# A change to a kernel

A Trainium2 kernel in raw Bass. Each change is traced through the code before it is run; then its result is given, and at the end why.

## The inputs

From the reference program:

~~~python
D_MODEL = 1024
BATCH = 1
SEQ = 256
DEPTH = 1
N_HEADS = 8
HEAD_DIM = 64
ATTN_WIDTH = N_HEADS * HEAD_DIM
IDX_HEADS = 8
IDX_DIM = 64
TOPK_MAX = 256
Q_BLOCK = 128
CONV_CH = 512
CONV_WIDTH = 31
D_FF = -(-8 * D_MODEL // (3 * 256)) * 256
N_MOD = 6
EPS = 1e-6
CHUNK = 64
N_MEM = 256
ROPE_THETA = 10000.0
NEG = -1e30
A_HEADS = 4
A_DK = 64
A_DV = 2 * A_DK
A_QK_W = A_HEADS * 2 * A_DK
A_WIDTH = A_HEADS * A_DV
B_HEADS = 8
B_DH = 64
B_WIDTH = B_HEADS * B_DH
B_LEFT_CHUNKS = 8
B_MAX_REL = 256
X_HEADS = 4
X_DH = D_MODEL // X_HEADS
D_FF_2 = -(-(8 * D_MODEL) // (3 * 256)) * 256
OFF_QA = 0
OFF_KA = OFF_QA + A_QK_W
OFF_VA = OFF_KA + A_QK_W
OFF_QB = OFF_VA + A_WIDTH
OFF_KB = OFF_QB + B_WIDTH
OFF_VB = OFF_KB + B_WIDTH
OFF_GA = OFF_VB + B_WIDTH
OFF_GB = OFF_GA + D_MODEL
IN_COLS = OFF_GB + D_MODEL
_drawn_inputs = setup_inputs
def setup_inputs(seed=0):
    out = dict(first_inputs(seed))
    for name, value in second_inputs(seed + 1).items():
        if name != "x":
            out[name + "_2"] = value
    return out
def setup_inputs(seed=0):
    import zlib
    import numpy as np
    out = dict(_drawn_inputs(seed))
    spreads = {}
    factors = {'norm_mix_g': 4.509,
     'b_dw': 6.16,
     'conv_ln_g': 8.0,
     'conv_ln_b': 8.0,
     'norm_ffn_g': 7.095,
     'lam_q1_2': 8.0,
     'lam_k1_2': 3.133,
     'rel_bias_2': 7.682,
     'norm_cross_g_2': 8.0,
     'norm_mem_g_2': 7.19,
     'lam_q2_2': 3.784,
     'lam_k2_2': 2.764,
     'norm_ffn_g_2': 8.0}
    for name, (base, spread) in spreads.items():
        noise = np.random.default_rng([zlib.crc32(name.encode()), seed]).standard_normal(out[name].shape)
        drawn = base * np.exp(spread * noise) if base else spread * noise
        out[name] = __import__('jax').numpy.asarray(drawn.astype(out[name].dtype))
    for name, factor in factors.items():
        out[name] = (out[name] * factor).astype(out[name].dtype)
    return out
~~~

## The kernel

This version passes the check below. Parts that the changes do not touch are left out, as marked.

~~~python
from contextlib import ExitStack
import concourse.bass as bass
from concourse import mybir
from concourse.alu_op_type import AluOpType as ALU
F32 = mybir.dt.float32
F32R = mybir.dt.float32r
ACT = mybir.ActivationFunctionType
AX_X = mybir.AxisListType.X
P = 128
SEQ = 256
TT = SEQ // P
D = 1024
# ... lines 13 to 19 left out
HEADS, DH = 8, 64
# ... lines 21 to 23 left out
CG = 4
# ... lines 25 to 33 left out
E_QA, E_KA, E_VA, E_QB, E_KB, E_VB, E_GA, E_GB = 0, 512, 1024, 1536, 2048, 2560, 3072, 4096
# ... lines 35 to 37 left out
IN2_COLS = (E_QB, E_KB, E_QA, E_KA, E_VB)
def constants(np):
    parts = {}
    i = np.arange(P)
    parts["ident"] = np.eye(P)
    parts["ones"] = np.ones((P, P))
    parts["half"] = np.full((P, KD), -0.5)
    parts["mean512"] = np.full((P, P), 1.0 / 512)
    rel = i[None, :] - i[:, None]
    parts["rel"] = np.concatenate([rel - P, rel], 1) * 8.0
    parts["causal"] = np.concatenate([np.zeros((P, P)), np.where(rel <= 0, 0.0, NEG)], 1)
    late = (i[None, :] // 64) > (i[:, None] // 64)
    parts["chunk"] = np.concatenate([np.zeros((P, P)), np.where(late, -8e30, 0.0)], 1)
# ... lines 51 to 55 left out
    at, n = {}, 0
    for name, a in parts.items():
        at[name] = (n, n + a.shape[1])
# ... lines 59 to 93 left out
    return max(q for q in range(p) if not native(q) and split_count(q) == split_count(p) - RING) + 1
N_H1, N_H2, N_FINAL1, N_M2, N_CR, N_F2, N_FINAL2 = range(7)
F_OF = {N_H1: 0, N_H2: 1, N_M2: 2, N_CR: 3, N_F2: 4}
V_MIX, V_FFN, V_MIX2, V_CROSS, V_MEM, V_FFN2, V_CLG, V_CLB, V_BDW, V_SUB, V_ADA = \
    0, 8, 16, 24, 32, 40, 48, 52, 56, 60, 61
V_ROWS = V_ADA + 48
FILL = (2,) + (1,) * 14 + (0,)
ADA_AT = (0, 1, 2, 7, 8, 9, 10, 11)
MIXED = (("h", E_VA), ("k", W), ("h", E_GA), ("h", E_GA + W), ("h", E_GB), ("h", E_GB + W), ("v", 0))
# ... lines 103 to 109 stand in the diff
LATE_TILES = {11: 1, 12: 1, 13: 1, 14: 1, 15: 3}
def filled(n, fill=FILL):
    return sum(fill[:max(n, 0)])
def build(nc, a, out):
    import numpy as np
    table, cols = constants(np)
    const_dram = nc.inline_tensor(table, name="shape_constants")
    cursor = [16512]
    def region(nbytes):
        at = cursor[0]
        cursor[0] += (nbytes + 31) // 32 * 32
        return at
    def sb(name, shape, dtype=F32, at=None):
        n = 4
        for s in shape[1:]:
            n *= s
        return nc.alloc_sbuf_tensor_at(name, shape, dtype, offset=region(n) if at is None else at)
# ... lines 127 to 132 left out
    z_at = region(2 * KF * SEQ * 4)
# ... lines 134 to 138 left out
    f_at = region(KD * SEQ * 4)
    f_h1 = sb("feature_rows_early", [P, KD, SEQ], at=f_at)
    mem_hi = sb("mem_hi", [P, KD, SEQ], F32R, at=f_at)
    m_at = region(KD * SEQ * 4)
    mem_lo = sb("mem_lo", [P, KD, SEQ], F32R, at=m_at)
    ada_start += [sb("ada_start4", [P, BLK], at=m_at), sb("ada_start5", [P, BLK], at=f_at)]
    g_at = region(2 * D * 4)
# ... lines 146 to 151 left out
    def C(name, lo=0, hi=None):
        c0, c1 = cols[name]
        return const[:, c0 + lo:(c1 if hi is None else c0 + hi)]
    ident, ones, mean512 = C("ident"), C("ones"), C("mean512")
# ... lines 156 to 163 left out
    wi_s = sb("index_weights", [P, TT, HEADS])
    lam = sb("lambda_parts", [P, 4, 64])
    kiT = sb("kiT", [P, SEQ])
    u_at = region(24576)
# ... lines 168 to 176 left out
    conv_in = sb("conv_in", [P, CG, PAD + SEQ], at=u_at + 14336)
    conv_out = sb("conv_out", [P, CG, SEQ], at=u_at + 14336 + 4576)
    conv_sq = sb("conv_sq", [P, CG, SEQ], at=u_at + 8192)
    qaT = sb("qaT", [P, CG, SEQ], at=u_at)
    kaT = sb("kaT", [P, CG, SEQ], at=u_at + 4096)
    qbT = sb("qbT", [P, CG, SEQ], at=u_at + 8192)
    kbT = sb("kbT", [P, CG, SEQ], at=u_at + 12288)
    rel_rows = sb("rel_bias_rows", [P, HEADS, SEQ], at=u_at + 16384)
    mem_rows = sb("mem_rows", [P, TT, D], at=u_at + 16384)
# ... lines 186 to 198 stand in the diff
    conv_lo = sb("conv_lo", [P, CG, SEQ], F32R, at=z_at + (IN1 + C_QI) * 4)
    ff_act = sb("silu_rows", [P, TT, GW], at=w_at)
    ff_hid = sb("hidden_rows", [P, TT, GW], at=w_at + 2048)
    tmp_rows = sb("tmp_rows", [P, TT, W], at=w_at + 4096)
    assert cursor[0] <= 229344, cursor[0]
    y_rows = z[:, :, C_V:C_V + W]
    y2_rows = z[:, :, W:2 * W]
    k_rows = mem_v = z[:, :, E_QB:E_QB + D]
    merged = z[:, :, 0:D]
    bank = [nc.alloc_psum_tensor(f"bank{i}", [P, W], F32) for i in range(8)]
# ... lines 209 to 231 left out
    sem = Named()
    FAMILIES = [("attention", ("a1_", "b_", "d_", "x_"),
                 {n: (16, 16, 8, 8) for n in ("scores", "turned", "pT", "pv")}
# ... lines 235 to 248 left out
    def after(tag, name, value):
        _, tags, counts = family(tag)
        base = sum(counts[name][:tags.index(tag)]) if name in counts else 0
        return event(tag, name), base + value
# ... lines 253 to 266 left out
        if n == 11:
            return ada_tail[:]
        if n == 10 or 16 <= n < 20:
            return ada_start[4 + n % 2][:]
        return ada_late[n % 2][:] if 12 <= n < 16 else ada_raw[:, n % 2, :]
    def ada_signal(n):
        return (ada_start_landed[n], 16) if n < 8 else (ada_landed[n % 2], 16 * ((n - 8) // 2 + 1))
    def pe_tiles(n):
# ... lines 275 to 281 stand in the diff
    @block.sync
    def _(sp):
        sp.dma_start(c_cols[:], a["c"].rearrange("o (k p) -> p (o k)", p=P), allow_slow_non_contiguous=True).then_inc(sem["c_landed"], 16)
        early = cols["half"][1]
        sp.dma_start(const[:, 0:early], const_dram[:, 0:early]).then_inc(sem["const_landed"], 16)
        rows = [("norm_mix_g", V_MIX, 8), ("norm_ffn_g", V_FFN, 8), ("norm_mix_g_2", V_MIX2, 8),
                ("norm_cross_g_2", V_CROSS, 8), ("norm_mem_g_2", V_MEM, 8), ("norm_ffn_g_2", V_FFN2, 8),
                ("conv_ln_g", V_CLG, 4), ("conv_ln_b", V_CLB, 4), ("b_dw", V_BDW, 4), ("subln_g_2", V_SUB, 1),
# ... lines 290 to 295 left out
        def load(b, src, wide=None, i=0, step=0):
# ... lines 297 to 305 left out
            elif wide == "pair":
# ... lines 307 to 338 left out
        def load_ff(b, win, wout):
            for j in range(2):
                load(b + j, pair_src(win, 4 * j, 0), "pair")
            with sp.Fori(0, 5) as i:
                for j in range(4):
                    load(b + 2 + j, pair_src(win, 4 * (j % 2), i * 2 + (1 + j // 2)), "pair", i, 8)
# ... lines 345 to 357 left out
        src = bass.AP(tensor=rb.tensor, offset=rb.offset + 1 + P, ap=[[1, P], [2 * SEQ + 1, HEADS], [1, SEQ]])
        sp.dma_start(rel_rows[:], src).then_inc(sem["rel_landed"], 16)
# ... lines 360 to 388 left out
    def _(pool):
# ... lines 390 to 405 left out
        def rstd(n):
            pool.wait_ge(nt["mean"], n + 1)
            pool.tensor_tensor(stat[:, 4:6], stat[:, 2:4], C("half", 0, 2), ALU.pow).then_inc(nt["rstd"], 1)
# ... lines 409 to 429 left out
        pool.tensor_tensor(stat[:, 62:64], stat[:, 60:62], C("half", 0, TT), ALU.pow).then_inc(sem["ln_rstd"], 1)
# ... lines 431 to 435 left out
        pool.tensor_tensor(stat[:, 52:54], stat[:, 50:52], C("half", 0, TT), ALU.pow).then_inc(sem["mem_rstd"], 1)
# ... lines 437 to 439 left out
        pool.tensor_tensor(stat[:, 24:32], stat[:, 16:24], C("half", 0, 8), ALU.pow).then_inc(sem["sub_rstd"], 1)
        rstd(N_CR)
        rstd(N_F2)
        for t in range(TT):
            pool.wait_ge(sem["final2_mean"], t + 1)
            pool.tensor_tensor(stat[:, 6 + t:7 + t], stat[:, 4 + t:5 + t], C("half", 0, 1), ALU.pow)\
                .then_inc(sem["final2_rstd"], 1)
    @block.tensor
    def _(pe):
# ... lines 449 to 453 left out
        def piece(p, u, j, n, i=0, kbase=0, norm=None, ready=None, hidden=None, pair=None, counted=True, free=None,
                  hi=a_hi, lo=a_lo, freed_by=None):
            if native(p):
                b, half = block_of(p)
# ... lines 458 to 469 left out
            for t in range(TT):
                if j == 0 and freed_by is not None:
                    pe.wait_ge(*freed_by)
                elif j == 0 and u >= 2 and hidden is None:
                    pe.wait_ge(acc_free[t], (u - (pair is None) if free is None else free) + i * 2)
                for kk in range(2):
                    kt = 2 * j + kk
                    ps = bank[2 * (u % 2 if pair is None else pair) + t][:]
                    if native(p):
                        w = raw[:, b % RAW, half * PIECE + kk * W:half * PIECE + (kk + 1) * W]
# ... lines 480 to 488 left out
        def turn(n, src):
            for g in range(4):
# ... lines 491 to 493 left out
                for kk in range(2):
                    kt = 2 * g + kk
                    for t in range(TT):
                        last = pe.transpose(bank[4 + g][:, kk * SEQ + t * P:kk * SEQ + (t + 1) * P],
                                            src[:, t, kt * P:(kt + 1) * P], ident)
                last.then_inc(nt["turned"], 1)
        def turn_x(ready, parts=((0, 0, KD), (1, 0, KD))):
            for t, k0, k1 in parts:
                pe.wait_ge(*ready(t, k1))
                for kt in range(k0, k1):
                    last = pe.transpose(bank[4 + kt // 2][:, (kt % 2) * SEQ + t * P:(kt % 2) * SEQ + (t + 1) * P],
                                        x[:, t, kt * P:(kt + 1) * P], ident)
                    if t == TT - 1 and kt % 2:
                        last.then_inc(nt["turned"], 1)
        def hold(n, b):
            for _ in range(n):
                pe.matmul(bank[b][:, 0:SEQ], ident, const[:, 0:SEQ], start=True, stop=True)
        def turn4(b0, src_cols, src, done, n=CG):
            for g in range((n + 1) // 2):
                for kk in range(min(2, n - 2 * g)):
                    c = src_cols + (2 * g + kk) * P
                    for t in range(TT):
                        last = pe.transpose(bank[b0 + g][:, kk * SEQ + t * P:kk * SEQ + (t + 1) * P],
                                            src[:, t, c:c + P], ident)
# ... lines 518 to 540 left out
        pe.transpose(bank[3][:, 0:V_ROWS], vec_rows[0:V_ROWS, :], ident[0:V_ROWS, 0:V_ROWS])
        for g in range(CG):
            last = pe.transpose(bank[3][:, P + g * TAPS:P + (g + 1) * TAPS], tap_rows[:, g * P:(g + 1) * P],
                                ident[0:TAPS, 0:TAPS])
# ... lines 545 to 582 left out
        LOGITS = [(t, h) for t in range(TT) for h in range(HEADS)]
        def logits(n0, n1):
            for n in range(n0, n1):
                t, h = LOGITS[n]
                keys = P * (t + 1)
                if n >= 2:
                    pe.wait_ge(sem["relu_done"], n - 1)
                half = slice(64 * (h % 2), 64 * (h % 2) + 64)
                pe.matmul(bank[4 + n % 2][:, 0:keys], qiT[half, h // 2, t * P:(t + 1) * P], kiT[half, 0:keys],
# ... lines 592 to 595 left out
        for s in range(1, 6):
            for j in range(4):
                piece(P_IN1 + 4 * s + j, U_IN1 + s, j, 4)
                if (s, j) == (1, 2):
                    for t in range(TT):
                        pe.wait_ge(acc_free[t], U_SMALL + 1)
                        last = pe.transpose(bank[4][:, t * HEADS:(t + 1) * HEADS], kiT[DH:SMALL, t * P:(t + 1) * P],
                                            ident[DH:SMALL, DH:SMALL])
# ... lines 604 to 628 left out
                elif (s, j) == (4, 1):
                    logits(11, 13)
                    evicted(3)
                    pe.wait_ge(sem["mod_copied"], 3)
                    turn4(6, C_Q, z, sem["q_turned"])
                    logits(13, 14)
                elif (s, j) == (4, 2):
                    logits(14, 16)
                elif (s, j) == (5, 0):
# ... lines 638 to 657 stand in the diff
            def values(n):
                h, t = STEPS[n]
                pe.wait_ge(*after(tag, "pT", n + 1))
                for kt in range(t + 1):
                    last = pe.matmul(bank[pv_banks + t][:, h * DH:(h + 1) * DH], pT[:, n % 2, kt, :],
                                     z[:, kt, v_cols + h * DH:v_cols + (h + 1) * DH],
                                     start=(kt == 0), stop=(kt == t))
                last.then_inc(event(tag, "pv"), 1)
# ... lines 666 to 673 stand in the diff
            if tag == "a1_":
                hold(2, 7)
            values(len(STEPS) - 1)
        def gate_pieces(n):
            for j in range(max(filled(n), 2), filled(n + 1)):
                piece(P_IN1 + 24 + j, U_IN1 + 6 + j // 4, j % 4, 4, pair=1)
        def ln_mean():
            pe.wait_ge(sem["conv_done"], CG * TAPS)
            pe.wait_ge(sem["shapes_landed"], 16)
# ... lines 683 to 695 left out
        def last_modulation(scores):
            scores(0)
            scores(1)
            piece(P_IN1 + 24, U_IN1 + 6, 0, 4, pair=1, free=U_IN1 + 5)
            evicted(5)
            piece(P_IN1 + 25, U_IN1 + 6, 1, 4, pair=1)
# ... lines 702 to 704 left out
        attention("a1_", qT, kT, C_V, 0, gate_pieces, last_modulation)
# ... lines 706 to 708 left out
        def turn_merged(tag, half):
            pe.wait_ge(*after(tag, "merged", TT * (half + 1)))
            for g in (2 * half, 2 * half + 1):
                for kk in range(2):
                    kt = 2 * g + kk
                    for t in range(TT):
                        last = pe.transpose(bank[4 + g][:, kk * SEQ + t * P:kk * SEQ + (t + 1) * P],
                                            z[:, t, kt * P:(kt + 1) * P], ident)
# ... lines 717 to 722 left out
        pe.wait_ge(*after("a1_", "max", 16))
# ... lines 724 to 775 left out
        def feed_forward(p, u, norm, tag, gate_slot=None, last_one=False):
            def turn_hidden(s, wait, i=0):
                pe.wait_ge(*after(tag, "hidden", wait + i * 4))
                for kk in range(2):
                    for t in range(TT):
                        last = pe.transpose(bank[4 + s % 2][:, kk * SEQ + t * P:kk * SEQ + (t + 1) * P],
                                            ff_hid[:, t, kk * P:(kk + 1) * P], ident)
# ... lines 783 to 812 left out
            for kt in range(2, split):
                if kt == 5 and not last_one:
                    pe.wait_ge(*after(tag, "hidden_lo", NSLAB_FF))
                    pe.wait_ge(sem["mem_landed"], 16)
                    for g in range(4):
                        for kk in range(2):
                            c = 2 * g + kk
                            for t in range(TT):
                                last = pe.transpose(bank[4 + g][:, kk * SEQ + t * P:kk * SEQ + (t + 1) * P],
                                                    mem_rows[:, t, c * P:(c + 1) * P], ident)
# ... lines 823 to 851 left out
        for j in range(3):
            piece(P_IN2 + 8 + j, U_IN2 + 2, j, 4)
            if j == 0:
# ... lines 855 to 857 left out
                turn4(4, E_QB, z, sem["t2"])
                turn4(6, E_KB, z, sem["t2"])
        piece(P_IN2 + 11, U_IN2 + 2, 3, 4)
        slab(P_IN2 + 12, U_IN2 + 3)
        for j in range(3):
            piece(P_IN2 + 16 + j, U_IN2 + 4, j, 4)
            if j == 0:
                pe.wait_ge(sem["t2_copied_act"], 2)
                pe.wait_ge(sem["t2_copied_dve"], 2)
                pe.wait_ge(sem["rope_sum"], TT)
                turn4(6, E_QA, z, sem["t2"])
        def last_input_piece(scores):
            scores(0)
# ... lines 871 to 876 stand in the diff
                  free=U_IN2 + 4 if j < 4 else None)
# ... lines 878 to 893 stand in the diff
            keys = P * (t + 1)
            for c in range(2):
                m = 2 * n + c
                if m >= len(D_BANKS):
                    pe.wait_ge(*after("d_", "max", m - len(D_BANKS) + 1))
                half = slice(64 * c, 64 * c + 64)
                last = pe.matmul(bank[D_BANKS[m % len(D_BANKS)]][:, 0:keys], qaT[half, h, t * P:(t + 1) * P],
                                 kaT[half, h, 0:keys], start=True, stop=True)
            last.then_inc(event("d_", "scores"), 1)
        def d_turn(n):
# ... lines 904 to 907 left out
            for kt in range(t + 1):
                last = pe.transpose(bank[6][:, kt * P:(kt + 1) * P], p_work[:, n % 2, 0, kt * P:(kt + 1) * P], ident)
            last.then_inc(event("d_", "turned"), 1)
        def d_values(n):
            h, t = DS[n]
            pe.wait_ge(*after("d_", "pT", n + 1))
            for kt in range(t + 1):
                last = pe.matmul(bank[t][:, h * P:(h + 1) * P], pT[:, n % 2, kt, :],
                                 z[:, kt, E_VA + h * P:E_VA + (h + 1) * P], start=(kt == 0), stop=(kt == t))
# ... lines 917 to 923 stand in the diff
        for n in range(len(DS)):
            if n:
                mixed_step(16 + n)
            d_turn(n)
            if n + 2 < len(DS):
                d_scores(n + 2)
            if n == 1:
                pe.wait_ge(sem["yb"], TT)
# ... lines 932 to 946 left out
        def value_piece(j):
            piece(P_V1 + j + 4 * (j // 2), U_V1, j, 4, hi=mem_hi, lo=mem_lo, pair=0, free=U_OUT2 + 1)
        def turn_q(half, b):
            for g in range(2):
                for kk in range(2):
                    kt = 4 * half + 2 * g + kk
                    for t in range(TT):
                        last = pe.transpose(bank[b + g][:, kk * SEQ + t * P:kk * SEQ + (t + 1) * P],
                                            qx_rows[:, t, kt * P:(kt + 1) * P], ident)
# ... lines 956 to 958 left out
        for j in range(4):
            piece(P_CQ + j, U_CQ, j, 4, norm=N_CR, pair=1, free=U_OUT2 + 2)
# ... lines 961 to 968 left out
        def x_scores(n):
# ... lines 970 to 978 left out
            last.then_inc(event("x_", "scores"), 1)
        def x_turn(n):
# ... lines 981 to 983 left out
            for kt in range(TT):
                last = pe.transpose(bank[6 + n % 2][:, kt * P:(kt + 1) * P], p_work[:, n % 2, 0, kt * P:(kt + 1) * P], ident)
# ... lines 986 to 993 left out
        for j in range(4):
            piece(P_CQ1 + j, U_CQ1, j, 4, pair=1, free=U_CQ + 1)
# ... lines 996 to 1014 left out
    def _(act):
        def conv(p, n=1, i=0):
            for q in range(p, p + n):
                if native(q):
                    continue
                b, half = block_of(q)
# ... lines 1021 to 1027 left out
                act.activation(w_hi[:, slot, 0:m], raw[:, b % RAW, half * PIECE:half * PIECE + m], ACT.Copy)\
# ... lines 1029 to 1039 left out
        def rows1(n, src, dst):
            act.wait_ge(nt["rstd"], n + 1)
            act.wait_ge(nt["sumsq"], TT * (n + 1))
            act.activation(dst[:, 1, :], src[:, 1, :], ACT.Copy, scale=stat[:, 5:6]).then_inc(nt["rows1"], 1)
        def features(n, f, gain, shift, first=None):
# ... lines 1045 to 1052 left out
            def rounded(g):
                act.wait_ge(nt["feat_dve" if g % 2 else "feat_act"], 2 * fi + g // 2 + 1)
                act.activation(a_hi[:, 2 * g:2 * g + 2, :], f[:, 2 * g:2 * g + 2, :], ACT.Copy).then_inc(nt["hi"], 1)
# ... lines 1056 to 1058 left out
            for g in range(1, 4):
                rounded(g)
                if first is not None:
                    conv(first + g)
        def features_x(n, gain):
            fi = F_OF[n]
            for g in range(4):
                act.wait_ge(nt["turned"], 4 * fi + g + 1)
                for kk in range(2):
                    kt = 2 * g + kk
                    last = act.activation(a_hi[:, kt, :], bank[4 + g][:, kk * SEQ:(kk + 1) * SEQ], ACT.Copy,
                                          scale=gain[:, kt:kt + 1])
                last.then_inc(nt["hi"], 1)
        def copy_pair(done, n, dst, b, copied):
            act.wait_ge(done, n)
            act.activation(dst, two(b), ACT.Copy).then_inc(copied, 1)
# ... lines 1075 to 1082 left out
        def slab_out(p, u, c, func, i=0, pair=None, scaled=False):
            for t in range(TT):
# ... lines 1085 to 1088 left out
                act.activation(z[:, t, bass.ds(i * (2 * W) + c, W)] if not isinstance(i, int) else z[:, t, c:c + W],
                               bank[2 * (u % 2 if pair is None else pair) + t][:], func,
                               scale=stat[:, 4 + t:5 + t] if scaled else 1.0).then_inc(acc_free[t], 1)
        def softmax_exp(tag, n):
            h, t = STEPS[n]
            keys = P * (t + 1)
# ... lines 1095 to 1097 left out
            act.activation(p_work[:, n % 2, 0, 0:keys], s_work[:, n % 2, 0, 0:keys], ACT.Exp, scale=-1.0,
                           bias=stat[:, 32 + n % 2:33 + n % 2], accum_out=stat[:, 36 + t * 8 + h:37 + t * 8 + h])\
                .then_inc(event(tag, "exp"), 1)
        def project_slabs(p, u, n):
            for s in range(n):
                for k in range(4):
                    if s == 4 and k == 3:
                        softmax_exp("b_", 0)
                        softmax_exp("b_", 1)
                    if s == 4 and k == 1:
                        copy_pair(sem["t2"], 5, qaT[:, 0:2, :], 6, sem["t2_copied_act"])
                    conv(p + 4 * s + 4 + k)
                    if s == 1 and k < 2:
                        copy_pair(sem["key_turned"], k + 1, mem_kT[:, 2 * k:2 * k + 2, :], 4 + k, sem["key_copied"])
                    if s == 2 and k == 0:
                        copy_pair(sem["t2"], 1, qbT[:, 0:2, :], 4, sem["t2_copied_act"])
                        copy_pair(sem["t2"], 3, kbT[:, 0:2, :], 6, sem["t2_copied_act"])
# ... lines 1115 to 1117 left out
                act.activation(z[:, 0, IN2_COLS[s]:IN2_COLS[s] + W], bank[2 * ((u + s) % 2)][:], ACT.Copy,
                               scale=stat[:, 4:5]).then_inc(acc_free[0], 1)
        def relu(n0, n1):
            for n in range(n0, n1):
                keys = P * (n // HEADS + 1)
# ... lines 1123 to 1125 left out
                act.activation(relu_t[:, n % 2, 0:keys], bank[4 + n % 2][:, 0:keys], ACT.Relu, scale=DH ** -0.5)\
                    .then_inc(sem["relu_done"], 1)
        def both(done, dst, b, copied):
            for g in range(2):
                copy_pair(done, g + 1, dst[:, 2 * g:2 * g + 2, :], b + g, copied)
        conv(P_SMALL, 4)
        slab_out(P_FIRST + 3, U_FIRST, IN1_COLS[0], ACT.Copy)
        conv(P_SMALL + 4)
        for t in range(TT):
            act.wait_ge(piece_used, P_SMALL + 1)
            act.activation(kiT[0:SMALL, t * P:(t + 1) * P], bank[2 * (U_SMALL % 2)][0:SMALL, t * P:(t + 1) * P], ACT.Copy)\
                .then_inc(acc_free[t], 1)
        for s in range(1, 6):
            for k in range(4):
                conv(P_IN1 + 4 * s + 4 + k)
                if (s, k) == (2, 2):
                    act.wait_ge(sem["pad_zeroed"], 1)
                    for g in range(2):
                        copy_pair(sem["conv_turned"], g + 1, conv_in[:, 2 * g:2 * g + 2, PAD:], 6 + g, sem["conv_in"])
# ... lines 1145 to 1151 left out
                    relu(6, 8)
                elif (s, k) == (4, 0):
                    relu(8, 11)
                elif (s, k) == (4, 1):
                    relu(11, 13)
                    both(sem["q_turned"], qT, 6, sem["q_moved"])
                    relu(13, 14)
                elif (s, k) == (4, 2):
                    relu(14, 16)
# ... lines 1161 to 1167 stand in the diff
                between(n)
                if started <= n + 1 < len(STEPS):
                    softmax_exp(tag, n + 1)
                weights(n)
                act.wait_ge(*after(tag, "turned", n + 1))
                if n >= 2:
# ... lines 1174 to 1179 stand in the diff
                    slab_out(P_IN1 + 24 + j, U_IN1 + 6 + j // 4, IN1_COLS[6 + j // 4], ACT.Copy, pair=1)
        def gate_weights(n):
            conv(P_IN1 + 28 + filled(n - 1), FILL[n - 1] if n else 0)
        softmax_steps("a1_", gate_out, gate_weights, 0)
        gate_out(16)
        gate_weights(16)
        for g in range(2):
            act.wait_ge(sem["y1_turned"], g + 1)
            act.activation(a_hi[:, 2 * g:2 * g + 2, :], two(6 + g), ACT.Copy).then_inc(sem["y1_hi"], 1)
# ... lines 1189 to 1200 left out
        for g in range(CG):
            last = act.activation(conv_in[:, g, 0:SEQ], conv_out[:, g, :], ACT.Silu,
                                  scale=vt[:, V_CLG + g:V_CLG + g + 1], bias=vt[:, V_CLB + g:V_CLB + g + 1])
            if g % 2:
                last.then_inc(sem["swish"], 1)
                act.wait_ge(sem["swish"], g // 2 + 1)
                act.activation(conv_hi[:, g - 1:g + 1, :], conv_in[:, g - 1:g + 1, 0:SEQ], ACT.Copy)\
# ... lines 1208 to 1210 left out
        def merged_hi(tag, half):
            for g in (2 * half, 2 * half + 1):
                act.wait_ge(*after(tag, "merged_turned", g + 1))
                act.activation(a_hi[:, 2 * g:2 * g + 2, :], two(4 + g), ACT.Copy).then_inc(event(tag, "hi"), 1)
# ... lines 1215 to 1235 left out
        def feed_forward(p, u, tag, following, scaled=False):
# ... lines 1237 to 1242 left out
            def hidden_hi(s, dst, i=0):
                act.wait_ge(*after(tag, "hidden_turned", s + 1 + i * 2))
                act.activation(dst, two(4 + s % 2), ACT.Copy).then_inc(event(tag, "hidden_hi"), 1)
# ... lines 1246 to 1260 left out
            else:
                for k in range(16):
# ... lines 1263 to 1270 left out
                    elif 3 <= k < 7:
                        g = k - 3
                        act.wait_ge(sem["mem_turned"], g + 1)
                        for kt in (2 * g, 2 * g + 1):
                            last = act.activation(mem_hi[:, kt, :], bank[4 + g][:, (kt % 2) * SEQ:(kt % 2 + 1) * SEQ],
                                                  ACT.Copy, scale=vt[:, V_MEM + kt:V_MEM + kt + 1])
# ... lines 1277 to 1285 left out
        for t in range(TT):
            act.wait_ge(*((piece_used, P_K0 + 4) if t else (acc_done, U_K0 + 1)))
            act.activation(k0_rows[:, t, :], bank[2 * (U_K0 % 2) + t][:], ACT.Copy, scale=stat[:, 52 + t:53 + t])\
                .then_inc(acc_free[t], 1)
        conv(P_IN2 + 3)
        sumsq(N_M2, x, xs_u, lambda t: (sem["final1_done"], t + 1))
        act.wait_ge(nt["rstd"], N_M2 + 1)
        project_slabs(P_IN2, U_IN2, 5)
        def mixed_out(n):
# ... lines 1295 to 1303 stand in the diff
            if kind == "k":
                act.wait_ge(sem["mem_rstd"], 1)
            for t in range(TT):
                if t == 0:
                    act.wait_ge(acc_done, U_IN2 + 5 + m + 1)
                else:
                    act.wait_ge(piece_used, P_IN2 + 20 + 4 * m + 4)
                scale = stat[:, 52 + t:53 + t] if kind in "kv" else stat[:, 4 + t:5 + t]
# ... lines 1312 to 1318 stand in the diff
            if n >= 2:
                act.wait_ge(*after("d_", "turned", n - 1))
            for c in range(2):
                k = 2 * (n % 2) + c
                act.activation(p_work[:, n % 2, c, 0:keys], s_work[:, n % 2, c, 0:keys], ACT.Exp, scale=-1.0,
                               bias=d_stat[:, k:k + 1], accum_out=d_stat[:, 8 + k:9 + k]).then_inc(event("d_", "exp"), 1)
        mixed_out(16)
        d_exp(0)
        for n in range(8):
            keys = P * (n % 2 + 1)
            if n:
                mixed_out(16 + n)
            if n + 1 < 8:
                d_exp(n + 1)
            mixed_weights(16 + n)
# ... lines 1334 to 1336 left out
            act.activation(pT[:, n % 2, 0:n % 2 + 1, :], bank[6][:, 0:keys].rearrange("p (k n) -> p k n", k=n % 2 + 1),
                           ACT.Copy).then_inc(event("d_", "pT"), 1)
        mixed_out(24)
        conv(P_IN2 + 20 + AHEAD_PIECES, LOOP_PIECES + 4 - AHEAD_PIECES)
        for g in range(2):
            act.wait_ge(sem["y2_turned"], 1 + g)
            act.activation(a_hi[:, 2 * g:2 * g + 2, :], two(6 + g), ACT.Copy).then_inc(sem["y2_hi"], 1)
        def gate_sigmoid(c0, half=None):
            for c in (c0, c0 + W) if half is None else (c0 + half * W,):
# ... lines 1346 to 1357 left out
        for g in range(2):
            act.wait_ge(sem["ya_feat"], g + 1)
            act.activation(a_hi[:, 4 + 2 * g:6 + 2 * g, :], f_u[:, 2 * g:2 * g + 2, :], ACT.Copy).then_inc(sem["y2_hi"], 1)
# ... lines 1361 to 1372 left out
        def query_out(c):
            act.wait_ge(acc_done, (U_CQ1 if c else U_CQ) + 1)
            act.activation(qx_rows[:, 0, c * W:(c + 1) * W], bank[2][:], ACT.Copy, scale=stat[:, 4:5])\
# ... lines 1376 to 1378 left out
        copy_pair(sem["qx_turned"], 1, qxT[:, 0:2, :], 6, sem["qx_copied_act"])
        conv(P_CQ1 + 1, 2)
        act.wait_ge(acc_done, U_V1 + 1)
        act.activation(mem_v[:, 0, W:2 * W], bank[0][:], ACT.Copy, scale=stat[:, 52:53]).then_inc(acc_free[0], 1)
# ... lines 1383 to 1394 left out
        for n in range(8):
# ... lines 1396 to 1400 left out
            act.activation(pT[:, n % 2, :, :], bank[6 + n % 2][:, 0:SEQ].rearrange("p (k n) -> p k n", k=2), ACT.Copy)\
                .then_inc(event("x_", "pT"), 1)
            if n == 0:
                copy_pair(sem["qx_turned"], 3, qxT[:, 4:6, :], 0, sem["qx_copied_act"])
# ... lines 1405 to 1421 left out
    def _(dve):
        def conv(p, n=1, i=0):
            for q in range(p, p + n):
                if native(q):
                    continue
                b, half = block_of(q)
# ... lines 1428 to 1430 left out
                dve.tensor_tensor(w_lo[:, slot, 0:m], raw[:, b % RAW, half * PIECE:half * PIECE + m],
# ... lines 1432 to 1440 left out
        def features(n, f, gain, shift, first=None):
# ... lines 1442 to 1453 left out
            if first is not None:
                conv(first)
# ... lines 1456 to 1461 left out
            for g in range(1, 4):
                residue(g)
                if first is not None:
                    conv(first + g)
# ... lines 1466 to 1479 left out
        def copy_pair(done, n, dst, b, copied):
            dve.wait_ge(done, n)
            dve.tensor_copy(dst, two(b)).then_inc(copied, 1)
# ... lines 1483 to 1516 left out
        def rope(i, op):
            c, t = (E_QA, E_KA)[i // 2], i % 2
            heads = z[:, t, c:c + W].rearrange("p (h d) -> p h d", d=DH)
            turned = z[:, t, E_GA:E_GA + W].rearrange("p (h d) -> p h d", d=DH)
            if op == 0:
                sn_lo = C("sin", t * DH, t * DH + 32).unsqueeze(1).to_broadcast([P, 8, 32])
                sn_hi = C("sin", t * DH + 32, (t + 1) * DH).unsqueeze(1).to_broadcast([P, 8, 32])
# ... lines 1524 to 1528 left out
            elif op == 1:
                cs = C("cos", t * DH, (t + 1) * DH).unsqueeze(1).to_broadcast([P, 8, DH])
# ... lines 1531 to 1538 left out
                dve.tensor_tensor_reduce(tmp_rows[:, 0, c * DH:(c + 1) * DH], lam[:, 2 * c, :], lam[:, 2 * c + 1, :],
                                         1.0, 0.0, ALU.mult, ALU.add, stat[:, 54 + c:55 + c]).then_inc(sem["lam_dots"], 1)
        def lambda_sum():
            dve.wait_ge(sem["lam_exp"], 1)
            dve.scalar_tensor_tensor(out=stat[:, 58:59], in0=stat[:, 56:57], scalar=0.8 - 0.6, in1=stat[:, 57:58],
                                     op0=ALU.add, op1=ALU.subtract).then_inc(sem["lambda"], 1)
        def band_step(n):
            h, t = STEPS[n]
            keys = P * (t + 1)
# ... lines 1548 to 1562 stand in the diff
            for s in range(n):
                for k in range(4):
                    conv(p + 4 * s + 4 + k)
                    if s == 4 and k == 2:
                        band_step(0)
                        band_step(1)
                    if s == 2 and k == 0:
                        copy_pair(sem["t2"], 2, qbT[:, 2:4, :], 5, sem["t2_copied_dve"])
                        copy_pair(sem["t2"], 4, kbT[:, 2:4, :], 7, sem["t2_copied_dve"])
# ... lines 1572 to 1575 left out
                    if s == 4 and k == 1:
                        copy_pair(sem["t2"], 6, qaT[:, 2:4, :], 7, sem["t2_copied_dve"])
# ... lines 1578 to 1593 left out
        def index_scores(n0, n1):
            dve.wait_ge(sem["shapes_landed"], 16)
            for n in range(n0, n1):
                t, h = n // HEADS, n % HEADS
                keys = P * (t + 1)
# ... lines 1599 to 1601 left out
                add = C("causal", SEQ - keys) if h == 0 else score[:, t, 0:keys]
                dve.scalar_tensor_tensor(out=score[:, t, 0:keys], in0=relu_t[:, n % 2, 0:keys], scalar=wi_s[:, t, h:h + 1],
# ... lines 1604 to 1617 left out
        def top_rounds(t, rounds, taps_between):
            row = score[:, t, 0:P * (t + 1)]
            dve.wait_ge(sem["score_step"], HEADS * (t + 1))
# ... lines 1621 to 1630 left out
        def top_mask(t):
            keys = P * (t + 1)
            row = score[:, t, 0:keys]
# ... lines 1634 to 1638 left out
            dve.tensor_tensor(row, row, C("causal", SEQ - keys), ALU.add).then_inc(sem["top_step"], 1)
            top_steps[0] += 2
        conv(P_SMALL)
        for s in range(2):
            for k in range(4):
                ada_ops(2 * k, 4 + s, ada_acc[:, s, :])
                conv(P_IN1 + 4 * s + 4 + k)
                if (s, k) == (1, 3):
                    dve.wait_ge(sem["wi_turned"], 1)
                    dve.tensor_scalar(wi_s[:], bank[4][:, 0:TT * HEADS].rearrange("p (t h) -> p t h", t=TT), HEADS ** -0.5,
# ... lines 1649 to 1689 left out
                elif (s, k) == (5, 0):
                    top_rounds(1, range(0, 2), 1)
                elif (s, k) == (5, 1):
                    top_rounds(1, range(2, 5), 1)
                elif (s, k) == (5, 2):
                    top_rounds(1, range(5, 7), 1)
                elif (s, k) == (5, 3):
                    top_rounds(1, range(7, 8), 1)
                    top_mask(1)
# ... lines 1699 to 1707 stand in the diff
            for m in range(late_done[0], late_done[0] + n):
                slab = 8 + m // 8
                if m == 8:
                    dve.wait_ge(*after("a1_", "exp", 16))
                ada_ops(m % 8, slab, ada_acc[:, LATE_SLOT[slab - 6], :], m % 8 + 1)
            late_done[0] += n
        dve.wait_ge(sem["top_step"], top_steps[0])
        selected_bias(0)
        for n, (h, t) in enumerate(STEPS):
            keys = P * (t + 1)
            dve.wait_ge(*after("a1_", "scores", n + 1))
# ... lines 1719 to 1725 stand in the diff
            conv_taps(min(here, 1))
            if n + 1 < len(STEPS):
                selected_bias(n + 1)
            conv_taps(max(here - 1, 0))
            if n in LATE_TILES:
                late_products(LATE_TILES[n])
            for m in range(n - 1, n if n < len(STEPS) - 1 else n + 1):
                if m >= 1:
# ... lines 1734 to 1751 left out
        head_outputs("a1_", 16, HEADS, lambda t: [t], y_rows, sem["y1"])
# ... lines 1753 to 1777 left out
        def merged_lo(tag, half):
            for g in (2 * half, 2 * half + 1):
# ... lines 1780 to 1816 left out
        for r in range(TT):
            last = dve.tensor_scalar(conv_sq[:, 0, r * P:(r + 1) * P], ident, stat[:, 62 + r:63 + r], None, ALU.mult)
# ... lines 1819 to 1856 left out
        def feed_forward(p, u, tag, gate, ada=None, scaled=False, last_one=False):
# ... lines 1858 to 1886 left out
            else:
                for k in range(16):
                    conv(p + 6 + k)
                    if k in ADA_AT:
                        m = ADA_AT.index(k)
# ... lines 1892 to 1934 left out
        def mixed_weights(n):
            conv(P_IN2 + 24 + filled(n, AHEAD2), AHEAD2[n])
        for n in range(len(STEPS)):
            if n >= 2:
                band_step(n)
            if n:
                mixed_weights(n - 1)
        mixed_weights(15)
        dve.wait_ge(sem["lambda"], 1)
        def d_max(n):
            par = n % 2
            keys = P * (par + 1)
            dve.wait_ge(*after("d_", "scores", n + 1))
            if n >= 2:
                dve.wait_ge(*after("d_", "exp", 2 * (n - 1)))
            for c in range(2):
                dve.tensor_tensor_reduce(s_work[:, par, c, 0:keys], bank[D_BANKS[(2 * n + c) % len(D_BANKS)]][:, 0:keys],
                                         C("chunk", SEQ - keys), -DH ** -0.5, 3e38, ALU.add, ALU.min,
# ... lines 1953 to 1969 left out
        head_outputs("b_", 16, HEADS, lambda t: [t], y2_rows, sem["yb"])
        d_mix(0)
        d_max(1)
        for n in range(8):
            if n:
                d_mix(n)
            mixed_weights(16 + n)
# ... lines 1977 to 2029 left out
        for g in (2, 3):
            copy_pair(sem["key_turned"], g + 1, mem_kT[:, 2 * g:2 * g + 2, :], 2 + g, sem["key_copied"])
        conv(P_CQ1)
        copy_pair(sem["qx_turned"], 2, qxT[:, 2:4, :], 7, sem["qx_copied_dve"])
# ... lines 2034 to 2048 left out
        for n in range(8):
            dve.wait_ge(*after("x_", "scores", n + 1))
# ... lines 2051 to 2059 left out
            elif n == 2:
                copy_pair(sem["qx_turned"], 4, qxT[:, 6:8, :], 1, sem["qx_copied_dve"])
# ... lines 2062 to 2092 left out
~~~

## The check

Each version is built for the chip and then run in the instruction-level simulator with its race detector on. The run must end, and the outputs must be finite and agree with the reference within bounds. A version can fail by a data race, a semaphore race, a deadlock, NaN or inf, wrong values, a read of memory that it has not written, or a refusal by the build. The simulator fills memory that was never written with NaN and refuses most reads of bytes that still belong to an earlier tile. The race detector takes semaphore waits and drains, with what follows from them, as order. Queue order serves between TensorE's matmuls and transposes, except in the row-tile case below; on another engine it does not order a compute instruction's write after an earlier compute instruction's read, whatever the distance. It also counts as data races, when nothing orders them, two engines on one PSUM bank and 32-partition quadrant, reads included; two matmuls from different row tiles of one tiling mode into one bank and quadrant; and two Pool instructions in which different Q7 cores both read or both write the same 16 partitions, the cores being counted from each operand's start partition. A wait on an engine's compute instruction covers its earlier compute instructions. Most reads of SBUF or PSUM bytes last written under another tensor's name are refused, padding included.

## Change 1, to the kernel above

~~~diff
--- before.py
+++ after.py
@@ -103,7 +103,7 @@
 FILL2 = (1,) * 24
 AHEAD2 = (0,) * 2 + (1,) * 22
 ROPE = (((0, 0), (0, 1)), ((0, 2), (1, 0)), ((1, 1), (1, 2)))
-TURN_AT = (1, 2)
+TURN_AT = (1, 2, 3, 4)
 LOOP_PIECES = sum(FILL2)
 AHEAD_PIECES = 4 + sum(AHEAD2)
 A1_TAPS = (1,) + (9,) * 10 + (7,)
@@ -186,13 +186,13 @@
     k0_rows = sb("key_rows_first", [P, TT, W], at=u_at + 8192)
     qxT = sb("qxT", [P, KD, SEQ], at=u_at)
     qx_rows = sb("qx_rows", [P, TT, D], at=u_at + 8192)
-    w_at = region(13 * 1024)
+    w_at = region(14 * 1024)
     ada_acc = sb("ada_acc", [P, 6, W], at=w_at)
     score = sb("score", [P, TT, SEQ], at=z_at + TT * IN1 * 4)
     s_work = sb("masked_scores", [P, 2, 2, SEQ], at=w_at + 2048)
     p_work = sb("probabilities", [P, 2, 2, SEQ], at=w_at + 6144)
     pT = sb("probabilities_T", [P, 2, TT, P], at=w_at + 10240)
-    bias_t = sb("bias_tile", [P, SEQ], at=w_at + 12288)
+    bias_t = sb("bias_tile", [P, 2, SEQ], at=w_at + 12288)
     relu_t = sb("relu_tile", [P, 2, SEQ], at=w_at + 6144)
     ada_late = [sb(f"ada_late{t}", [P, BLK], at=z_at + (t * IN1 + C_GA) * 4) for t in range(TT)]
     conv_hi = sb("conv_hi", [P, CG, SEQ], F32R, at=z_at + C_QI * 4)
@@ -275,7 +275,10 @@
         return (1, 1, 1, 1, 0, 0, 0, 1)[n]
     def ada_count(slab):
         return 8 * slab - sum(pe_tiles(n) for n in range(min(2 * slab, 8)))
-    STEPS = [(h, t) for h in range(HEADS) for t in range(TT)]
+    STEPS = [(2 * pair + e, t) for pair in range(HEADS // 2) for t in range(TT) for e in range(2)]
+    SCORE_BANKS = (4, 5, 7)
+    def score_bank(n):
+        return bank[SCORE_BANKS[n % len(SCORE_BANKS)]]
     block = nc.Block()
     ctx = ExitStack()
     ctx.enter_context(block)
@@ -638,20 +641,21 @@
                     evicted(4)
                     pe.wait_ge(sem["q_moved"], 2)
                     turn4(6, C_K, z, sem["k_turned"])
-        def attention(tag, q, k, v_cols, pv_banks, between, first):
+        def attention(tag, q, k, v_cols, pv_banks, between, first, beside=lambda n: None):
             def scores(n):
                 h, t = STEPS[n]
                 keys = P * (t + 1)
                 half = slice(64 * (h % 2), 64 * (h % 2) + 64)
-                if n >= 2:
-                    pe.wait_ge(*after(tag, "max", n - 1))
-                pe.matmul(bank[4 + n % 2][:, 0:keys], q[half, h // 2, t * P:(t + 1) * P], k[half, h // 2, 0:keys],
+                if n >= 3:
+                    pe.wait_ge(*after(tag, "max", n - 2))
+                pe.matmul(score_bank(n)[:, 0:keys], q[half, h // 2, t * P:(t + 1) * P], k[half, h // 2, 0:keys],
                           start=True, stop=True).then_inc(event(tag, "scores"), 1)
             def turn_p(n):
                 h, t = STEPS[n]
                 pe.wait_ge(*after(tag, "exp", n + 1))
                 if n >= 1:
                     pe.wait_ge(*after(tag, "pT", n))
+                beside(n)
                 for kt in range(t + 1):
                     last = pe.transpose(bank[6][:, kt * P:(kt + 1) * P], p_work[:, n % 2, 0, kt * P:(kt + 1) * P], ident)
                 last.then_inc(event(tag, "turned"), 1)
@@ -666,8 +670,9 @@
             first(scores)
             for n in range(len(STEPS)):
                 turn_p(n)
-                if n + 2 < len(STEPS):
+                if n % 2 == 0 and n + 2 < len(STEPS):
                     scores(n + 2)
+                    scores(n + 3)
                 between(n)
                 if n >= 1:
                     values(n - 1)
@@ -871,6 +876,7 @@
             scores(1)
             piece(P_IN2 + 19, U_IN2 + 4, 3, 4)
             pe.wait_ge(sem["t2_copied_act"], 3)
+            pe.wait_ge(sem["t2_copied_dve"], 3)
         def mixed_piece(j):
             hi, lo = (a_hi, a_lo) if MIXED[j // 4][0] == "h" else (mem_hi, mem_lo)
             piece(P_IN2 + 20 + j, U_IN2 + 5 + j // 4, j % 4, 4, pair=1, hi=hi, lo=lo,
@@ -878,16 +884,17 @@
         def mixed_step(n):
             for j in range(filled(n, FILL2), filled(n + 1, FILL2)):
                 mixed_piece(j)
+        def turn_keys(n):
+            if n - 1 in TURN_AT:
+                pe.wait_ge(sem["t2_copied_act"], 4 + TURN_AT.index(n - 1))
             if n in TURN_AT:
                 g = TURN_AT.index(n)
                 pe.wait_ge(sem["rope_sum"], 2 * TT)
-                pe.wait_ge(*((sem["t2_copied_act"], 4) if g else (sem["t2_copied_dve"], 3)))
-                for kk in range(2):
-                    c = E_KA + (2 * g + kk) * P
-                    for t in range(TT):
-                        last = pe.transpose(bank[7][:, kk * SEQ + t * P:kk * SEQ + (t + 1) * P], z[:, t, c:c + P], ident)
+                for t in range(TT):
+                    last = pe.transpose(bank[6][:, SEQ + t * P:SEQ + (t + 1) * P],
+                                        z[:, t, E_KA + g * P:E_KA + (g + 1) * P], ident)
                 last.then_inc(sem["t2"], 1)
-        attention("b_", qbT, kbT, E_VB, 0, mixed_step, last_input_piece)
+        attention("b_", qbT, kbT, E_VB, 0, mixed_step, last_input_piece, turn_keys)
         DS = [(h, t) for h in range(4) for t in range(TT)]
         def d_scores(n):
             h, t = DS[n]
@@ -917,7 +924,7 @@
             last.then_inc(event("d_", "pv"), 1)
         pe.wait_ge(*after("b_", "max", 16))
         pe.wait_ge(*after("b_", "pT", 16))
-        pe.wait_ge(sem["t2_copied_act"], 5)
+        pe.wait_ge(sem["t2_copied_act"], 7)
         d_scores(0)
         mixed_step(16)
         d_scores(1)
@@ -1161,7 +1168,7 @@
                 elif (s, k) == (5, 0):
                     both(sem["k_turned"], kT, 6, sem["k_moved"])
             slab_out(P_IN1 + 4 * s + 3, U_IN1 + s, IN1_COLS[s], ACT.Sigmoid if s == 1 else ACT.Copy)
-        def softmax_steps(tag, between, weights, started):
+        def softmax_steps(tag, between, weights, started, beside=lambda n: None):
             for n in range(started, 1):
                 softmax_exp(tag, n)
             for n, (h, t) in enumerate(STEPS):
@@ -1174,6 +1181,7 @@
                     act.wait_ge(*after(tag, "pv", n - 1))
                 act.activation(pT[:, n % 2, 0:t + 1, :], bank[6][:, 0:P * (t + 1)].rearrange("p (k n) -> p k n", k=t + 1),
                                ACT.Copy).then_inc(event(tag, "pT"), 1)
+                beside(n)
         def gate_out(n):
             for j in range(filled(n - 1), filled(n)):
                 if j % 4 == 3:
@@ -1295,9 +1303,6 @@
             for j in range(filled(n - 1, FILL2), filled(n, FILL2)):
                 if j % 4 == 3:
                     mixed_slab_out(j // 4)
-            if n - 1 in TURN_AT:
-                g = TURN_AT.index(n - 1)
-                copy_pair(sem["t2"], 7 + g, kaT[:, 2 * g:2 * g + 2, :], 7, sem["t2_copied_act"])
         def mixed_slab_out(m):
             kind, c = MIXED[m]
             dst = c if kind == "h" else E_QB + c
@@ -1312,7 +1317,12 @@
                 act.activation(z[:, t, dst:dst + W], bank[2 + t][:], ACT.Copy, scale=scale).then_inc(acc_free[t], 1)
         def mixed_weights(n):
             conv(P_IN2 + 24 + filled(n, AHEAD2), AHEAD2[n])
-        softmax_steps("b_", mixed_out, mixed_weights, 2)
+        def keys_out(n):
+            if n in TURN_AT:
+                g = TURN_AT.index(n)
+                act.wait_ge(sem["t2"], 7 + g)
+                act.activation(kaT[:, g, :], bank[6][:, SEQ:2 * SEQ], ACT.Copy).then_inc(sem["t2_copied_act"], 1)
+        softmax_steps("b_", mixed_out, mixed_weights, 2, keys_out)
         def d_exp(n):
             keys = P * (n % 2 + 1)
             act.wait_ge(*after("d_", "max", 2 * n + 2))
@@ -1548,15 +1558,15 @@
             if n == 0:
                 dve.wait_ge(sem["rel_landed"], 16)
             if t == 0:
-                if n:
-                    dve.wait_ge(*after("b_", "max", n))
-                dve.scalar_tensor_tensor(out=bias_t[:], in0=rel_rows[:, h, ::-1], scalar=8.0, in1=C("chunk"),
+                if n >= 2:
+                    dve.wait_ge(*after("b_", "max", n - 1))
+                dve.scalar_tensor_tensor(out=bias_t[:, h % 2, :], in0=rel_rows[:, h, ::-1], scalar=8.0, in1=C("chunk"),
                                          op0=ALU.mult, op1=ALU.add).then_inc(event("b_", "bias"), 1)
                 dve.wait_ge(*after("b_", "bias", h + 1))
             dve.wait_ge(*after("b_", "scores", n + 1))
             if n >= 2:
                 dve.wait_ge(*after("b_", "exp", n - 1))
-            dve.tensor_tensor_reduce(s_work[:, n % 2, 0, 0:keys], bank[4 + n % 2][:, 0:keys], bias_t[:, SEQ - keys:],
+            dve.tensor_tensor_reduce(s_work[:, n % 2, 0, 0:keys], score_bank(n)[:, 0:keys], bias_t[:, h % 2, SEQ - keys:],
                                      -DH ** -0.5, 3e38, ALU.add, ALU.min, stat[:, 32 + n % 2:33 + n % 2])\
                 .then_inc(event("b_", "max"), 1)
         def project_slabs(p, u, n):
@@ -1699,9 +1709,9 @@
         def selected_bias(n):
             h, t = STEPS[n]
             keys = P * (t + 1)
-            if n:
-                dve.wait_ge(*after("a1_", "max", n))
-            dve.scalar_tensor_tensor(out=bias_t[:, 0:keys], in0=C("rel", SEQ - keys), scalar=2.0 ** -(h + 1),
+            if n >= 2:
+                dve.wait_ge(*after("a1_", "max", n - 1))
+            dve.scalar_tensor_tensor(out=bias_t[:, n % 2, 0:keys], in0=C("rel", SEQ - keys), scalar=2.0 ** -(h + 1),
                                      in1=score[:, t, 0:keys], op0=ALU.mult, op1=ALU.add).then_inc(event("a1_", "bias"), 1)
         late_done = [0]
         def late_products(n):
@@ -1719,7 +1729,7 @@
             dve.wait_ge(*after("a1_", "bias", n + 1))
             if n >= 2:
                 dve.wait_ge(*after("a1_", "exp", n - 1))
-            dve.tensor_tensor_reduce(s_work[:, n % 2, 0, 0:keys], bank[4 + n % 2][:, 0:keys], bias_t[:, 0:keys],
+            dve.tensor_tensor_reduce(s_work[:, n % 2, 0, 0:keys], score_bank(n)[:, 0:keys], bias_t[:, n % 2, 0:keys],
                                      -DH ** -0.5, 3e38, ALU.add, ALU.min, stat[:, 32 + n % 2:33 + n % 2])\
                 .then_inc(event("a1_", "max"), 1)
             here = A1_TAPS[n] if n < len(A1_TAPS) else 0
~~~

### Trace

1. The hunks in order.
 - TURN_AT grows to (1, 2, 3, 4).
 - The region at w_at grows from 13 to 14 KiB, and bias_t becomes [P, 2, SEQ] at w_at+12288.
 - STEPS becomes pair, then t, then e. SCORE_BANKS (4, 5, 7) and score_bank are new.
 - PE `attention`: scores waits on max n-2 from n=3, two scores are issued on even steps, and `beside(n)` sits in turn_p.
 - last_input_piece gains a wait for t2_copied_dve 3.
 - The key turning leaves mixed_step for turn_keys, which writes bank 6 columns 256:512.
 - d_scores waits for t2_copied_act 7 instead of 5.
 - ACT: softmax_steps gains `beside(n)`. The kaT copy leaves mixed_out for keys_out.
 - DVE: band_step and selected_bias use two bias slots, and both max reads use score_bank(n).

2. STEPS by hand: n=0 (0,0), 1 (1,0), 2 (0,1), 3 (1,1), 4 (2,0), 5 (3,0), ..., 14 (6,1), 15 (7,1). All 16 pairs occur once. The visible users (`h, t = STEPS[n]`) take both values, and stat column 36+t*8+h is distinct for each pair. In `values`, each group in bank t, columns h*64, runs its one or two matmuls back to back, so a later start that clears the bank's bits finds no group open. head_outputs runs after 16 steps.

3. Are the right scores issued? `first` gives 0 and 1; even n gives n+2 and n+3: 2,3 at n=0; 8,9 at n=6; 14,15 at n=12; none at n=14. The count is 16. Banks: n=0→4, 1→5, 2→7, 3→4, 14→7, 15→4. Scores(3) overwrites bank 4 after max 1, which is step 0's read. Scores(15) waits for max 13, step 12, which had bank 4. A bank now meets both row halves (h0 at step 0, h1 at step 3). Queue order would not serve across row tiles, but the max wait puts the DVE read, and so the earlier matmul, before the new one. Closed.

4. Can the pair of scores deadlock? scores(n+3) waits for a max count of n+1, i.e. step n, the same count as the old scores(n+2). turn_p(n) has already waited for exp n+1, which needs max n+1. The wait is already met. The gate pieces behind it are not delayed by anything new.

5. Who else holds bank 7? In a1, turn4(6, C_K) fills banks 6 and 7 and ACT copies them into kT with k_moved. Scores(2) comes after turn_p(0), which waits for exp 1. That exp stands after those copies on ACT, and the wait covers them. Earlier DVE reads, ahead of max(0), are covered the same way because the exp follows max(0). Lines 702 to 704, after last_modulation, are left out, but any reader queued before max(0) or exp(0) is covered. `hold(2, 7)` comes after turn_p(15) has waited for exp 16, which follows every max, step 14's read of bank 7 included.

6. Bank 7 in b: turn4(6, E_QA) fills 6 and 7; ACT copies 6, DVE copies 7. last_input_piece now waits for t2_copied_act 3 and `pe.wait_ge(sem["t2_copied_dve"], 3)`, before scores(2). Could the new wait hang? DVE does the third copy at s==4, k==1, before band_step(0), needing only t2 6, already issued. It does not hang. Scores 0 and 1 use banks 4 and 5, whose QB copies were covered by the waits for 2 before turn4 of E_QA. After the loop, `after("b_", "max", 16)` precedes d_scores(0).

7. Bias slots. selected_bias(n) writes n%2 after max n-1, which covers step n-2, the last reader. At n=2 that is max 1; at n=15, max 14. The read waits for bias n+1. In band_step, writes happen at n=0 (h0), 1 (h1), 4 (h2), 5 (h3). Head 2's write at n=4 waits for max 3, covering step 2, head 0's last read. Head 3's at n=5 waits for max 4, covering step 3. Bias counts reach 1, 2, 3, 4 in that order, matching `"bias", h + 1`. At t=1 the slot was already awaited on the same engine. Nothing is open here.

8. Key turning on bank 6. At n=1 PE waits for exp 2, pT 1 (step 0's copy), rope_sum 4, then transposes z columns E_KA..E_KA+127 into columns 256:512, raises t2 to 7, then transposes p into 0:128 and raises turned. ACT waits for turned 2, copies pT, then keys_out(1) waits for t2 7, copies into kaT[:, 0, :] and makes t2_copied_act 4. Does PE write bank 6 while ACT reads its other half? turn_keys(2) first waits for t2_copied_act 4+0, after the pT 2 wait. Step 3 waits for 5, step 4 for 6, step 5 for 7. The bank conflict is closed on each trip: `beside(n)` stands before both sorts of transposes.

9. Counts and shapes: t2 stood at 6 (2+2+2) and goes to 7, 8, 9, 10, as `7 + g`. t2_copied_act stood at 3 and goes to 7, as d_scores wants. Each g carries 128 features by 256 tokens, so kaT[:, g, :] is [P, 256] against a source of 256 columns. ACT may read PSUM, and the output lies in SBUF in fp32.

10. Does the earlier rope_sum wait hang? It now stands before mixed piece 1. The DVE loop over STEPS prints only band_step and mixed_weights, so the rope work is queued ahead of band_step(2) and asks nothing printed of PE step 1. The exact rope lines are left out. Do the keys survive to step 4? Mixed slabs write E_VA, E_KB, E_GA, E_GB and E_QB, none of them 512:1024. y2_rows does cover 512:1024, but head_outputs("b_") is after the 16 steps. They survive.

11. Space: bias_t ends at w_at+14336, exactly the new region's end. Regions grow by 1 KiB against 229344. The total cannot be formed from the printed lines.

12. ACT order: keys_out(n) follows the pT increment and waits only for a t2 that PE issued before `turned`. No cycle appears.

13. Weighing: the riskiest new access is the key transposes sharing bank 6 with ACT's reads, closed by `pe.wait_ge(sem["t2_copied_act"], 4 + TURN_AT.index(n - 1))` together with the pT wait. Bank 7's new use is closed by the exp 1 and t2_copied_dve 3 waits. What remains are unseen rope lines and the space total. The forecast is that the change passes.

Verdict before the run: it passes the check (chance of passing: 82 in 100).

### Result

The version passed the check. It also gave the right result on a Trainium2 chip.

## Why change 1 passed

A near version failed with a data race:

~~~text
PsumBankConflict: PSUM bank conflict (core 0): Activation READ(bank6) and the earlier PE WRITE(bank6) both use PSUM bank 6, partitions 0-31, and nothing orders them: the earlier instruction is PE instruction #2107 and engine Activation is only synchronized with PE instructions through #2093.
Prior Instruction I-2736 :  PE Matmult out=[dt.float32@bank6_set+384:[[512, 128], [1, 128]]] in=[dt.float32@constants_73_set:[[1416, 128], [1, 128]], dt.float32@z_projected_55_set+5704:[[10384, 128], [1, 128]]] start_tensor_calc=True stop_tensor_calc=True is_transpose=True tile_size=(128, 128) tile_position=(0, 0)  update:S[t2]++1
[cut]
~~~

From that version to this one:

~~~diff
--- before.py
+++ after.py
@@ -642,5 +642,5 @@
                     pe.wait_ge(sem["q_moved"], 2)
                     turn4(6, C_K, z, sem["k_turned"])
-        def attention(tag, q, k, v_cols, pv_banks, between, first):
+        def attention(tag, q, k, v_cols, pv_banks, between, first, beside=lambda n: None):
             def scores(n):
                 h, t = STEPS[n]
@@ -656,4 +656,5 @@
                 if n >= 1:
                     pe.wait_ge(*after(tag, "pT", n))
+                beside(n)
                 for kt in range(t + 1):
                     last = pe.transpose(bank[6][:, kt * P:(kt + 1) * P], p_work[:, n % 2, 0, kt * P:(kt + 1) * P], ident)
@@ -884,13 +885,15 @@
             for j in range(filled(n, FILL2), filled(n + 1, FILL2)):
                 mixed_piece(j)
+        def turn_keys(n):
+            if n - 1 in TURN_AT:
+                pe.wait_ge(sem["t2_copied_act"], 4 + TURN_AT.index(n - 1))
             if n in TURN_AT:
                 g = TURN_AT.index(n)
                 pe.wait_ge(sem["rope_sum"], 2 * TT)
-                pe.wait_ge(sem["t2_copied_act"], 3 + g)
                 for t in range(TT):
                     last = pe.transpose(bank[6][:, SEQ + t * P:SEQ + (t + 1) * P],
                                         z[:, t, E_KA + g * P:E_KA + (g + 1) * P], ident)
                 last.then_inc(sem["t2"], 1)
-        attention("b_", qbT, kbT, E_VB, 0, mixed_step, last_input_piece)
+        attention("b_", qbT, kbT, E_VB, 0, mixed_step, last_input_piece, turn_keys)
         DS = [(h, t) for h in range(4) for t in range(TT)]
         def d_scores(n):
@@ -1166,5 +1169,5 @@
                     both(sem["k_turned"], kT, 6, sem["k_moved"])
             slab_out(P_IN1 + 4 * s + 3, U_IN1 + s, IN1_COLS[s], ACT.Sigmoid if s == 1 else ACT.Copy)
-        def softmax_steps(tag, between, weights, started):
+        def softmax_steps(tag, between, weights, started, beside=lambda n: None):
             for n in range(started, 1):
                 softmax_exp(tag, n)
@@ -1179,4 +1182,5 @@
                 act.activation(pT[:, n % 2, 0:t + 1, :], bank[6][:, 0:P * (t + 1)].rearrange("p (k n) -> p k n", k=t + 1),
                                ACT.Copy).then_inc(event(tag, "pT"), 1)
+                beside(n)
         def gate_out(n):
             for j in range(filled(n - 1), filled(n)):
@@ -1300,8 +1304,4 @@
                 if j % 4 == 3:
                     mixed_slab_out(j // 4)
-            if n - 1 in TURN_AT:
-                g = TURN_AT.index(n - 1)
-                act.wait_ge(sem["t2"], 7 + g)
-                act.activation(kaT[:, g, :], bank[6][:, SEQ:2 * SEQ], ACT.Copy).then_inc(sem["t2_copied_act"], 1)
         def mixed_slab_out(m):
             kind, c = MIXED[m]
@@ -1318,5 +1318,10 @@
         def mixed_weights(n):
             conv(P_IN2 + 24 + filled(n, AHEAD2), AHEAD2[n])
-        softmax_steps("b_", mixed_out, mixed_weights, 2)
+        def keys_out(n):
+            if n in TURN_AT:
+                g = TURN_AT.index(n)
+                act.wait_ge(sem["t2"], 7 + g)
+                act.activation(kaT[:, g, :], bank[6][:, SEQ:2 * SEQ], ACT.Copy).then_inc(sem["t2_copied_act"], 1)
+        softmax_steps("b_", mixed_out, mixed_weights, 2, keys_out)
         def d_exp(n):
             keys = P * (n % 2 + 1)
~~~

The easiest place to break is bank 6, where the key transposes and the probability transposes now share one bank with two ACT copies.

In the near version the key transposes ran in `mixed_step`, after `turn_p(n)` had already raised `turned`. At step 1 ACT's pT copy waits only for `turned`, so a later PE write to bank 6 was unordered with it. The message names that write: its input offset 5704 is 5192 + 512, which is t=1, `E_KA`, g=0, step 1, and it carries `update:S[t2]++1`. The ACT read is not named; it is likely step 1's pT copy.

Here `beside(n)` issues the key transposes before the probability transposes. Their `turned` increment therefore covers both, by the check's rule that a wait on an engine's compute instruction covers its earlier compute instructions. PE's wait for `"pT", n` precedes `beside(n)`, so the previous copy is done.

`keys_out` reads the bank after the pT copy, and the next step's `pe.wait_ge(sem["t2_copied_act"], 4 + TURN_AT.index(n - 1))` holds both sorts of PE writes. The near version had that wait only in front of the key transposes, so its next probability transposes were likely exposed too (not run). The deciding bank and quadrant rule is in the check, and the Trainium skill's PSUM page says collisions raise a hardware error.

The trace in hindsight. The forecast was right, and step 8 decided it. It gives the right order (keys, then `turned`, then both ACT copies, then the `t2_copied_act` wait), though it does not say outright that `turned` covers the key transposes.

One phrase in step 8 is false: "`beside(n)` stands before both sorts of transposes". The key transposes are inside `beside(n)`; what stands before both sorts is the wait at the head of `turn_keys`. Step 3's "A bank now meets both row halves" is also wrong in its "now": in the old order bank 4 held head 0 at step 0 and head 1 at step 2, so it met both halves already. The max wait that step 3 names is what orders them.

The other printed counts hold on recounting: banks 4, 5, 7; bias waits 3 and 4; `t2` 7 to 10; `t2_copied_act` 4 to 7; 14336 bytes.

Steps 2, 5, 10 and 11 lean on left-out lines: `head_outputs`, the lines after `last_modulation`, the rope work and the space total. The pass settles these for this run.

To carry over. When an extra PE write is put into a PSUM bank and quadrant that another engine is reading, check that it is issued before the increment that reader waits for or itself waits for that read, and that every PE write there after that increment is ordered after all of that engine's copies out of it.
